# A change to a kernel

A Trainium2 kernel in raw Bass. Each change is traced through the code before it is run; then its result is given, and at the end why.

## The inputs

From the reference program:

~~~python
D_MODEL = 1024
BATCH = 1
SEQ = 256
DEPTH = 2
CHUNK = 64
N_META = 16
SB_HEADS = 8
SB_HEAD_DIM = 64
SB_WIDTH = SB_HEADS * SB_HEAD_DIM
CONV_CH = D_MODEL // 2
CONV_K = 31
D_FF = 2816
Q_BLOCK = 128
NORM_EPS = 1e-6
LN_EPS = 1e-5
IN_SIZES = [SB_WIDTH, SB_WIDTH, SB_WIDTH, CONV_CH, CONV_CH, D_MODEL, D_MODEL]
IN_SPLITS = [int(s) for s in np.cumsum(IN_SIZES)[:-1]]
IN_WIDTH = int(sum(IN_SIZES))
N_MIXERS = 4
RMS_EPS = 1e-6
D_FF_2 = ((8 * D_MODEL // 3 + 255) // 256) * 256
DA_HEAD_DIM = 64
DA_HEADS = D_MODEL // (2 * DA_HEAD_DIM)
DA_QBLOCK = 128
RT_HEADS = 4
RT_KEY_DIM = D_MODEL // RT_HEADS
RT_VAL_DIM = 2 * RT_KEY_DIM
RT_CHUNK = 128
SG_WIDTH = 3 * D_MODEL
SG_GROUPS = 8
SG_CHUNK = 128
LRU_WIDTH = ((4 * D_MODEL // 3 + 255) // 256) * 256
LRU_BLOCK = 128
LRU_BLOCKS = LRU_WIDTH // LRU_BLOCK
CONV_WIDTH = 4
RG_C = 8.0
_drawn_inputs = setup_inputs
def setup_inputs(seed=0):
    out = dict(first_inputs(seed))
    for name, value in second_inputs(seed + 1).items():
        if name != "x":
            out[name + "_2"] = value
    return out
def setup_inputs(seed=0):
    import zlib
    import numpy as np
    out = dict(_drawn_inputs(seed))
    spreads = {}
    factors = {'ffn1_norm_2': 3.791,
     'ffn2_norm_2': 5.923,
     'da_q_gain_2': 4.668,
     'da_k_gain_2': 5.247,
     'da_subln_2': 10.688,
     'rt_subln_2': 58.0}
    for name, (base, spread) in spreads.items():
        noise = np.random.default_rng([zlib.crc32(name.encode()), seed]).standard_normal(out[name].shape)
        drawn = base * np.exp(spread * noise) if base else spread * noise
        out[name] = __import__('jax').numpy.asarray(drawn.astype(out[name].dtype))
    for name, factor in factors.items():
        out[name] = (out[name] * factor).astype(out[name].dtype)
    return out
~~~

## The kernel

This version passes the check below. Parts that the changes do not touch are left out, as marked.

~~~python
import math
from contextlib import ExitStack
import numpy as np
import concourse.bass as bass
from concourse import mybir
D = 1024
KD = D // 128
META = 16
SEQ = 256
T = META + SEQ
FF = 2816
FT = FF // 128
# ... lines 13 to 15 left out
RING = 4
CONV_K = 31
CH = 4
SB_HEADS = 8
# ... lines 20 to 35 left out
def bases():
    out, p, p8, p11, a, f = [], 0, 0, 0, 0, 0
    for kind in PHASES:
        out.append(dict(P=p, P8=p8, P11=p11, A=a, F=f))
        for count, cols in STREAM[kind]:
            p += count
            if cols == K8:
                p8 += count
            else:
                p11 += count
        a += ACCS[kind]
        f += FT if kind == "ffn" else 0
    return out, p, p8, p11
BASE, PANELS, PANELS8, PANELS11 = bases()
COLS = [c for kind in PHASES for count, c in STREAM[kind] for _ in range(count)]
LN_EXP, SILU = "natural_log_exp_and_others", "silu_and_others"
def first_col(y):
    return 0 if y <= LAST_MIX else META
def u_base(y):
# ... lines 55 to 64 stand in the diff
    ALU = mybir.AluOpType
    ACT = mybir.ActivationFunctionType
    AX = mybir.AxisListType
    ctx = ExitStack()
    with ctx:
        def sb(name, shape, dt=f32, where=None):
            return (where or ctx).enter_context(nc.sbuf_tensor(name, shape, dt))
        def sem(name):
            return ctx.enter_context(nc.semaphore(name))
# ... lines 74 to 77 left out
        u_hi = sb("u_hi", [128, KD, T], f32r)
        u_lo = sb("u_lo", [128, KD, T], f32r)
        sq = sb("sq", [128, T])
# ... lines 81 to 83 left out
        rms_eps, ln_eps, one = (epsilons[:, i:i + 1] for i in range(3))
        consts = sb("consts", [128, 7, 128])
        mean_d, mean_512, mean_128, mean_64, ident, ones_f, tri_f = (consts[:, i, :] for i in range(7))
# ... lines 87 to 94 left out
        def conv_w(l, c, k):
            return sgain[:, (l * CH + c) * (CONV_K + 3) + k:(l * CH + c) * (CONV_K + 3) + k + 1]
# ... lines 97 to 107 left out
        with ExitStack() as area:
            proj = sb("proj", [128, 36, T], f32, area)
            cpad = sb("cpad", [128, CH, CPAD + T], f32, area)
            qk = sb("qk", [128, 16, T], f32r, area)
# ... lines 112 to 118 left out
            lk_lo = sb("lk_lo", [128, SW], f32r, area)
            at_hi = sb("at_hi", [128, 2, SW], f32r, area)
            at_lo = sb("at_lo", [128, 2, SW], f32r, area)
# ... lines 122 to 127 stand in the diff
            dsq = sb("dsq", [128, 2, SEQ], f32, area)
            drq = sb("drq", [128, 2, SEQ], f32, area)
            dn = sb("dn", [128, 2, SEQ], f32, area)
# ... lines 131 to 168 left out
        bank = [ctx.enter_context(nc.psum_tensor(f"bank{i}", [128, 512], f32)) for i in range(8)]
        NORM = bank[7]
        raw_loaded = [sem(f"raw_loaded{i}") for i in range(RING)]
        hi_ready, lo_ready, panel_used = sem("hi_ready"), sem("lo_ready"), sem("panel_used")
        a_evac = sem("a_evac")
        h_done, u_hi_ready, u_ready = sem("h_done"), sem("u_hi_ready"), sem("u_ready")
        sq_done, ssq_done = sem("sq_done"), sem("ssq_done")
        norm_full, log_done, R_ready, eps_set = (sem(s) for s in ("norm_full", "log_done", "R_ready", "eps_set"))
        silu_done, prod_done = sem("silu_done"), sem("prod_done")
        hid_hi_ready, hid_ready = sem("hid_hi_ready"), sem("hid_ready")
# ... lines 179 to 185 stand in the diff
        m_hi_ready, m_ready, gate_done = (sem(s) for s in ("m_hi_ready", "m_ready", "gate_done"))
        r2_log, d_ro_log, d_rq_log, r_ro_log = (
            sem(s) for s in ("r2_log", "d_ro_log", "d_rq_log", "r_ro_log"))
        qk_hi_ready, qk_ready, vt_full, v_hi_ready, v_ready = (
            sem(s) for s in ("qk_hi_ready", "qk_ready", "vt_full", "v_hi_ready", "v_ready"))
        z_full, az_done, e_done, l_done, nlk_done = (
            sem(s) for s in ("z_full", "az_done", "e_done", "l_done", "nlk_done"))
        ls_done, nlk_masked, lk_hi_ready, lk_ready, c_full = (
            sem(s) for s in ("ls_done", "nlk_masked", "lk_hi_ready", "lk_ready", "c_full"))
        arg_done, ex_done, ex_masked, at_hi_ready, at_ready = (
            sem(s) for s in ("arg_done", "ex_done", "ex_masked", "at_hi_ready", "at_ready"))
        o_full, ao_hi_ready, ao_ready = (sem(s) for s in ("o_full", "ao_hi_ready", "ao_ready"))
        d_sq_done, d_qksum, d_rq_done, d_n_done, d_n_hi, d_n_ready = (
            sem(s) for s in ("d_sq_done", "d_qksum", "d_rq_done", "d_n_done", "d_n_hi", "d_n_ready"))
        d_vt_full, d_v_hi, d_v_ready, d_s_full, d_sc_done, d_max_done = (
            sem(s) for s in ("d_vt_full", "d_v_hi", "d_v_ready", "d_s_full", "d_sc_done", "d_max_done"))
# ... lines 202 to 214 left out
        def win(y):
            return slice(first_col(y), T)
        def width(y):
            return T - first_col(y)
        def products(pe, out, slot, k, x_hi, x_lo, first, last):
            w_h, w_l = whi[:, slot, k * 128:k * 128 + 128], wlo[:, slot, k * 128:k * 128 + 128]
            pe.matmul(out, w_h, x_hi, start=first, stop=False)
            pe.matmul(out, w_h, x_lo, start=False, stop=False)
            return pe.matmul(out, w_l, x_hi, start=False, stop=last)
        def act_split(act, n, it=0):
            if not isinstance(it, int) or n < PANELS:
                act.wait_ge(raw_loaded[n % RING], 16 * (n // RING + 1) + 16 * it)
                if n >= RING:
                    act.wait_ge(panel_used, n - RING + 1 + RING * it)
                act.activation(whi[:, n % RING, 0:COLS[n]], raw[:, n % RING, 0:COLS[n]],
                               ACT.Copy).then_inc(hi_ready, 1)
# ... lines 231 to 235 left out
        def act_update(act, y, f):
# ... lines 237 to 239 left out
            act.activation(u_hi[:, f, win(y)], h[:, f, win(y)], ACT.Copy,
                           scale=gain[:, y, f:f + 1]).then_inc(u_hi_ready, 1)
# ... lines 242 to 248 left out
        def pool_update(pool, y):
            for f in range(KD):
# ... lines 251 to 256 left out
                else:
# ... lines 258 to 261 left out
                    pool.tensor_tensor(ssq[:, win(y)], ssq[:, win(y)], sq[:, win(y)],
                                       ALU.add).then_inc(ssq_done, 1)
        def norm_step(t):
            return 0 if t <= RT_HEADS else 1
        def pe_norm(pe, y):
# ... lines 267 to 269 left out
            pe.matmul(NORM[:, 0:width(y)], mean_d, ssq[:, win(y)],
                      start=True, stop=True).then_inc(norm_full, 1)
        def act_norm(act, y):
            act.preload_act_table_set(LN_EXP)
            act.wait_ge(norm_full, y + 1)
            act_rsqrt(act, R[:, win(y)], NORM[:, 0:width(y)], rms_eps, log_done, y + 1, R_ready)
        def act_rsqrt(act, out, src, eps, log_done, count, done):
# ... lines 277 to 282 stand in the diff
                half = KD // 2
                sp.dma_start(proj[:, half * i:half * i + half, :],
                             xT[D // 2 * i:D // 2 * (i + 1), :].rearrange("(f p) t -> p f t", p=128))\
                  .then_inc(x_loaded[i], 16)
            load_x(0)
            def panels(n0, count, src, d0, cols):
                def group(it, empty=False):
                    for j in range(RING):
                        n = n0 + j
                        if not empty:
                            sp.wait_ge(lo_ready, n - RING + 1 + RING * it)
                        sp.dma_start(raw[:, n % RING, 0:cols], src[d0 + j + RING * it, :, :])\
                          .then_inc(raw_loaded[n % RING], 16)
                        if empty and j == 0:
                            load_x(1)
                first = 1 if n0 == 0 else 0
                if first:
                    group(0, empty=True)
                with sp.Fori(first, count // RING) as it:
                    group(it)
# ... lines 303 to 317 left out
        def _(pe):
# ... lines 319 to 356 left out
            def mix(y, l):
                b = BASE[y]
                P, A = b["P"], b["A"]
                W2, N2 = win(y + 1), width(y + 1)
                flat = qk[:, :, :].rearrange("p a t -> p (a t)")
                def in_panel(j, it=0, cols=T):
                    pe.wait_ge(lo_ready, P + j + 1 + RING * it)
                    pe.wait_ge(a_evac, A + j - 3 + RING * it)
                    for k in range(KD):
                        if j == 0 and isinstance(it, int) and k in (0, KD - 2, KD - 1):
                            pe.wait_ge(u_ready, u_base(y) + (KD - 2 if k == 0 else k + 1))
                        mm = products(pe, bank[(A + j) % 4][:, 0:cols], (P + j) % RING, k, u_hi[:, k, T - cols:T],
                                      u_lo[:, k, T - cols:T], k == 0, k == KD - 1)
                    mm.then_inc(panel_used, 1)
                def scores(hd):
# ... lines 372 to 376 left out
                    for i, (s0, c0, w) in enumerate(S_TILES):
                        for n, (kt, qt) in enumerate(((0, 8), (0, 12), (4, 8))):
                            ks, qs = (kt + f) * T + s0, (qt + f) * T + s0
                            mm = pe.matmul(bank[6][:, c0:c0 + w], flat[rows, ks:ks + 128],
# ... lines 381 to 383 left out
                def transpose_v():
                    pe.wait_ge(a_evac, A + 20)
                    vf = proj[:, :, :].rearrange("p a t -> p (a t)")
                    for i, (bk, (s0, _, _)) in enumerate(zip((4, 5, 7), S_TILES)):
                        for f in range(4):
                            at = (V_SLOT + f) * T + s0
                            mm = pe.transpose(bank[bk][:, f * 128:f * 128 + 128], vf[:, at:at + 128], ident)
                        mm.then_inc(vt_full, 1)
                def suffix_sums(hd):
# ... lines 393 to 397 left out
                    for n, lk in enumerate((lk_hi, lk_lo)):
                        for i, (s0, c0, w) in enumerate(S_TILES):
                            for i2, (s2, c2, w2) in enumerate(S_TILES[i:]):
                                at = c0 + s2 - s0
                                mm = pe.matmul(bank[4][:, at:at + w2], (ones_r if i2 else tri_r)[:, :],
# ... lines 403 to 405 left out
                def weighted_values(hd):
# ... lines 407 to 409 left out
                    else:
                        pe.wait_ge(ao_ready, SB_HEADS * l + hd)
                    cols = slice(128 * (hd // 2), 128 * (hd // 2) + 128)
                    for i, (s0, c0, w) in enumerate(S_TILES):
                        for n, (vv, at) in enumerate(((v_hi, at_hi), (v_hi, at_lo), (v_lo, at_hi))):
                            mm = pe.matmul(bank[5][:, s0:T], vv[:, i, cols], at[:, hd % 2, c0:c0 + w],
                                           start=(i == 0 and n == 0), stop=(i == 2 and n == 2),
                                           skip_group_check=True)
                    mm.then_inc(o_full, 1)
                pe.wait_ge(const_r, 2)
                in_panel(0)
                pe_norm(pe, y)
                for j in range(1, 4):
                    in_panel(j)
                with pe.Fori(1, 5) as it:
                    for j in range(RING):
                        in_panel(j, it)
# ... lines 427 to 466 stand in the diff
                b = BASE[y]
                pe.wait_ge(lo_ready, b["P"] + j + 1)
                pe.wait_ge(a_evac, b["A"] + j - 1)
                for k in range(KD):
                    if j == 0 and k in (0, KD - 2, KD - 1):
                        pe.wait_ge(u_ready, u_base(y) + (KD - 2 if k == 0 else k + 1))
                    mm = products(pe, bank[j % 2][:, 0:SEQ], (b["P"] + j) % RING, k, u_hi[:, k, META:T],
                                  u_lo[:, k, META:T], k == 0, k == KD - 1)
                mm.then_inc(panel_used, 1)
            def da(y):
                b = BASE[y]
                def out_tiles(f0, f1, k0, k1):
                    if k0 == 0:
                        pe.wait_ge(a_evac, b["A"] + 24)
                    pe.wait_ge(d_y_ready, k1)
                    for f in range(f0, f1):
# ... lines 483 to 485 left out
                        for k in range(k0, k1):
                            first = f % 2 == 0 and k == 0
                            w_h, w_l = (w[:, n % RING, k * 128:k * 128 + 128] for w in (whi, wlo))
                            for i, (w, x) in enumerate(((w_h, dy_hi), (w_h, dy_lo), (w_l, dy_hi))):
                                mm = pe.matmul(bank[f // 2][:, SEQ * (f % 2):SEQ * (f % 2) + SEQ], w, x[:, k, :],
# ... lines 491 to 494 left out
                for t in range(DA_HEADS + 3):
# ... lines 496 to 499 left out
                    if t >= 3:
# ... lines 501 to 504 left out
                        for i, (c0, t0) in enumerate(((0, 0), (256, 128))):
                            for n, (vv, aa) in enumerate(((dv_hi, dT_hi), (dv_hi, dT_lo), (dv_lo, dT_hi))):
                                mm = pe.matmul(bank[3][:, t0:SEQ], vv[:, hd % 2, 128 * i:128 * i + 128],
# ... lines 508 to 510 left out
                    if 1 <= t <= DA_HEADS:
                        pe.wait_ge(a_evac, b["A"] + 3 * t)
                        for i in range(2):
                            mm = pe.transpose(bank[2][:, 128 * i:128 * i + 128],
# ... lines 515 to 632 left out
        def _(act):
# ... lines 634 to 654 left out
            def ffn(y):
                b, W = BASE[y], win(y)
                act_norm(act, y)
                def pair(it):
                    for p in range(2):
# ... lines 660 to 665 left out
                        act.activation(hid_hi[:, f, W], pr[:, p, W], ACT.Copy).then_inc(hid_hi_ready, 1)
# ... lines 667 to 669 left out
                for p in range(2):
                    f = FT - 2 + p
                    n = b["P"] + 2 * f
                    act.wait_ge(a_evac, b["A"] + 2 * f + 1)
                    act.activation(sl[:, p, W], gt[:, p, W], ACT.Silu).then_inc(silu_done, 1)
                    act_split(act, n + RING)
                    act_split(act, n + 1 + RING)
                    act.wait_ge(prod_done, b["F"] + f + 1)
                    act.activation(hid_hi[:, f, W], pr[:, p, W], ACT.Copy).then_inc(hid_hi_ready, 1)
                out_proj(y, b["P"] + 2 * FT, 2)
            def mix(y, l):
                b = BASE[y]
# ... lines 682 to 687 stand in the diff
                        act.wait_ge(a_evac, A + j + 1)
                        act.activation(proj[:, B_SLOT + j - 4, :], proj[:, B_SLOT + j - 4, :],
                                       ACT.Sigmoid).then_inc(b_gate, 1)
                    if 8 <= j < 16:
                        i = j - 8
# ... lines 693 to 699 stand in the diff
                        if t >= 1:
                            act.wait_ge(ls_done, H + t)
                        act.activation(ez[:, :], bank[6][:, 0:SW], ACT.Abs).then_inc(az_done, 1)
                        act.wait_ge(az_done, H + t + 1)
# ... lines 704 to 717 stand in the diff
                            act.activation(v_hi[:, i, :], bank[bk][:, :], ACT.Copy).then_inc(v_hi_ready, 1)
                    if t < SB_HEADS:
                        act.wait_ge(nlk_masked, H + t + 1)
                        if t >= 1:
                            act.wait_ge(c_full, H + t)
                        act.activation(lk_hi[:, :], nlk[:, :], ACT.Copy).then_inc(lk_hi_ready, 1)
                    if 1 <= t <= SB_HEADS:
# ... lines 725 to 761 stand in the diff
                        act.wait_ge(m_done, KD * l + f + 1)
                        act.activation(qk[:, f, W2], proj[:, G_SLOT + f, W2], ACT.Copy).then_inc(m_hi_ready, 1)
                out_proj(y, P + 44, 1)
            def da(y):
                b = BASE[y]
                P, A = b["P"], b["A"]
                act_norm(act, y)
                for t in range(DA_HEADS + 3):
                    if 2 <= t <= DA_HEADS + 1:
                        act.wait_ge(d_nmax, t - 1)
                        for i, (c0, w) in enumerate(((0, 128), (128, 256))):
                            for m in range(2):
                                j = 2 * i + m
                                act.activation(dp[:, m, c0:c0 + w], dsc[:, m, c0:c0 + w], ACT.Exp,
                                               bias=dst[:, 4 + j:5 + j], accum_out=dst[:, 8 + j:9 + j])\
# ... lines 777 to 808 left out
            def rt(y):
                b = BASE[y]
                P, A = b["P"], b["A"]
# ... lines 812 to 871 left out
        def _(dve):
# ... lines 873 to 889 left out
            def out_proj(y, n0, per_tile, factor, N, sources=None):
                W = win(y if N == width(y) else y + 1)
# ... lines 892 to 904 left out
            def ffn(y):
                b, N, W = BASE[y], width(y), win(y)
                def tile(n, g, F, f, p, it, last):
# ... lines 908 to 914 left out
                    dve.wait_ge(a_evac, g + 2 + it4)
                    dve.tensor_tensor(pr[:, p, W], sl[:, p, W], up[:, p, W], ALU.mult).then_inc(prod_done, 1)
                    dve_split(dve, n + 1 + RING, it)
                    dve.wait_ge(hid_hi_ready, F + 1 + it2)
                    dve.tensor_tensor(hid_lo[:, f, W], pr[:, p, W], hid_hi[:, f, W], ALU.subtract)\
                       .then_inc(hid_ready, 1)
                dve.wait_ge(R_ready, y + 1)
                with dve.Fori(0, FT // 2 - 1) as it:
                    for p in range(2):
                        tile(b["P"] + 2 * p, b["A"] + 2 * p, b["F"] + p, 2 * it + p, p, it, False)
                for p in range(2):
                    f = FT - 2 + p
                    tile(b["P"] + 2 * f, b["A"] + 2 * f, b["F"] + f, f, p, 0, True)
                out_proj(y, b["P"] + 2 * FT, 2, 0.5, N)
            def mix(y, l):
# ... lines 930 to 938 stand in the diff
                    cols = T if j < 20 else N2
                    src, dst = bank[(A + j) % 4][:, 0:cols], proj[:, PLACE[j], T - cols:T]
                    if 8 <= j < 12:
                        dve.scalar_tensor_tensor(out=dst, in0=src, scalar=64 ** -0.5, in1=R[:, :],
                                                 op0=ALU.mult, op1=ALU.mult).then_inc(a_evac, 1)
# ... lines 944 to 965 stand in the diff
                    if 5 <= j < 9:
                        c = j - 5
                        dve.wait_ge(b_gate, CH * l + c + 1)
                        dve.wait_ge(pad_done, l + 1)
                        dve.tensor_tensor(cpad[:, c, CPAD:CPAD + T], proj[:, B_SLOT + c, :],
                                          proj[:, A_SLOT + c, :], ALU.mult).then_inc(cin_done, 1)
                    if 9 <= j < 17:
                        i = j - 9
                        hi, lo = (8 + i, 12 + i) if i < 4 else (i - 4, i)
                        dve.wait_ge(qk_hi_ready, 8 * l + i + 1)
# ... lines 976 to 982 stand in the diff
                        hd = t - 3
                        rows = slice(64 * (hd % 2), 64 * (hd % 2) + 64)
# ... lines 985 to 992 stand in the diff
                            dve.tensor_tensor(v_lo[:, i, :], bank[bk][:, :], v_hi[:, i, :],
                                              ALU.subtract).then_inc(v_ready, 1)
                    if t < SB_HEADS:
# ... lines 996 to 999 left out
                            dve.wait_ge(arg_done, H + t - 1)
                        dve.scalar_tensor_tensor(out=nlk[:, :], in0=bank[6][:, 0:SW], scalar=0.0, in1=ez[:, :],
# ... lines 1002 to 1008 stand in the diff
                        if t >= 2:
# ... lines 1010 to 1055 stand in the diff
                        dve.tensor_tensor(qk[:, KD + f, W2], proj[:, G_SLOT + f, W2], qk[:, f, W2],
                                          ALU.subtract).then_inc(m_ready, 1)
                out_proj(y, P + 44, 1, 1.0, N2)
            def da(y):
                b = BASE[y]
                P, A, W = b["P"], b["A"], win(y)
# ... lines 1062 to 1064 left out
                def read_out(j, dst):
                    dve.wait_ge(panel_used, P + j + 1)
                    dve.tensor_tensor(dst, bank[j % 2][:, 0:SEQ], R[:, W], ALU.mult).then_inc(a_evac, 1)
                    dve_split(dve, P + j + RING)
# ... lines 1069 to 1136 left out
            def rt(y):
                b = BASE[y]
                P, A, W = b["P"], b["A"], win(y)
# ... lines 1140 to 1228 left out
        def _(pool):
# ... lines 1230 to 1236 left out
            for y, kind in enumerate(PHASES):
                if kind in ("mix", "da", "rt"):
                    pool.wait_ge(panel_used, BASE[y]["P"])
# ... lines 1240 to 1242 left out
                    pool.dma_start(dst[:, :], cst[:, at:at + w]).then_inc(table_loaded, 16)
                    tables += 1
                if kind == "mix":
# ... lines 1246 to 1265 stand in the diff
SMALLS = 2 * CH * (CONV_K + 3) + 3 + 16
CONST_LOADS = 3
def tables():
# ... lines 1269 to 1272 left out
    parts += [(np.arange(w)[None, :] - p > 0) for _, _, w in S_TILES]
# ... lines 1274 to 1278 left out
def kernel(**inputs):
# ... lines 1280 to 1284 left out
    def panels(w, tiles):
        K, F = w.shape
        parts = K // 128 // tiles
        return w.reshape(parts, tiles, 128, F // 128, 128).transpose(3, 0, 2, 1, 4)            .reshape(F // 128 * parts, 128, tiles * 128)
    def pairs(w):
        q = panels(w, 4)
        return q.reshape(q.shape[0] // 2, 2, 128, 512).transpose(0, 2, 1, 3).reshape(-1, 128, 1024)
    p8, p11 = [], []
    def feed_forward(gate, up, down):
        p8.append(_np.stack([panels(gate, 8), panels(up, 8)], 1).reshape(-1, 128, K8))
        p11.append(panels(down, HALF))
# ... lines 1296 to 1303 stand in the diff
        feed_forward(w[:, :FF], w[:, FF:], x["ffn1_w_out_2"][l])
        if l == 0:
            w = panels(x["da_w_in_2"][0], 8)
            p8.append(w.reshape(3, DA_HEADS, 128, K8).transpose(1, 0, 2, 3).reshape(24, 128, K8))
            p8.append(panels(x["da_w_out_2"][0], 8))
        else:
            w = panels(x["rt_w_in_2"][0], 8)
            order = [t for h in range(RT_HEADS) for t in (2 * h, 2 * h + 1, 8 + 2 * h, 9 + 2 * h, *range(16 + 4 * h, 20 + 4 * h))]
            p8.append(w[order + list(range(32, 48))])
            p8.append(panels(x["rt_w_out_2"][0], 8))
# ... lines 1314 to 1340 left out
~~~

## The check

Each version is built for the chip and then run in the instruction-level simulator with its race detector on. The run must end, and the outputs must be finite and agree with the reference within bounds. A version can fail by a data race, a semaphore race, a deadlock, NaN or inf, wrong values, a read of memory that it has not written, or a refusal by the build. The simulator fills memory that was never written with NaN and refuses most reads of bytes that still belong to an earlier tile.

## Change 1, to the kernel above

~~~diff
--- before.py
+++ after.py
@@ -55,10 +55,16 @@
     return KD * (y if y <= FINAL else y - 1)
 S_TILES = [(0, 0, T), (128, T, T - 128), (256, T + T - 128, T - 256)]
 SW = S_TILES[2][1] + S_TILES[2][2]
-PLACE = list(range(12, 20)) + list(range(4, 12)) + list(range(0, 4)) + list(range(20, 36))
+PLACE = [*range(12, 20), *range(4, 12), *range(0, 4), *range(28, 36), *range(20, 28)]
 A_SLOT, B_SLOT, V_SLOT, Q_SLOT, K_SLOT, G_SLOT = 12, 16, 0, 4, 8, 20
 CPAD = CONV_K - 1
-TAPS_AT = 5
+DVE_CONV, DVE_TAPS, DVE_HEAD_TAPS = (0, 1), 2, 3
+POOL_CONV, POOL_TAPS, POOL_HEAD_TAPS = (2, 3), 3, 2
+TAP_RING = 4
+GATES_AT = [1] * 12 + [1, 0] * 4
+def gate_panels(half):
+    n = sum(GATES_AT[:half])
+    return range(20 + n, 20 + n + GATES_AT[half]) if half < len(GATES_AT) else range(0)
 def build(nc, w8, w11, xT, small, cst, lam, outT):
     f32 = mybir.dt.float32
     f32r = mybir.dt.float32r
@@ -122,6 +128,7 @@
             ao_hi = sb("ao_hi", [128, 4, T], f32r, area)
             ao_lo = sb("ao_lo", [128, 4, T], f32r, area)
             smask = sb("smask", [128, SW], f32, area)
+            tprod = sb("tprod", [128, TAP_RING, T], f32, area)
         with ExitStack() as area:
             dist = sb("dist", [128, 384], f32, area)
             dqk = sb("dqk", [128, 2, 2, SEQ], f32, area)
@@ -179,7 +186,8 @@
         gain_loaded, const_loaded, const_r = (sem(s) for s in ("gain_loaded", "const_loaded", "const_r"))
         x_loaded = [sem(f"x_loaded{i}") for i in range(2)]
         lam_step, lam_exp, table_loaded, stored = (sem(s) for s in ("lam_step", "lam_exp", "table_loaded", "stored"))
-        pad_done, b_gate, cin_done, tap_done = (sem(s) for s in ("pad_done", "b_gate", "cin_done", "tap_done"))
+        pad_done, b_gate, cin_done, tap_done, tap_product, pool_tap_done = (
+            sem(s) for s in ("pad_done", "b_gate", "cin_done", "tap_done", "tap_product", "pool_tap_done"))
         ysum_step, mu_full, yc_done, ysq_done = (sem(s) for s in ("ysum_step", "mu_full", "yc_done", "ysq_done"))
         var_full, r2_done, yn_done, ysilu = (sem(s) for s in ("var_full", "r2_done", "yn_done", "ysilu"))
         co_hi_ready, co_ready, m_done = (sem(s) for s in ("co_hi_ready", "co_ready", "m_done"))
@@ -277,6 +285,8 @@
             act.activation(out, src, ACT.Ln, bias=eps).then_inc(log_done, 1)
             act.wait_ge(log_done, count)
             act.activation(out, out, ACT.Exp, scale=-0.5).then_inc(done, 1)
+        def pool_tap(i):
+            return POOL_CONV[i % len(POOL_CONV)], i // len(POOL_CONV)
         @block.sync
         def _(sp):
             def load_x(i):
@@ -427,40 +437,43 @@
                 for t in range(SB_HEADS + 2):
                     if t < SB_HEADS:
                         scores(t)
-                        in_panel(20 + 2 * t, cols=N2)
+                    for j in gate_panels(2 * t):
+                        in_panel(j, cols=N2)
                     if t == 0:
                         transpose_v()
+                    if t == SB_HEADS:
+                        pe.wait_ge(ysum_step, 3 * (l + 1))
+                        pe.matmul(bank[7][:, 0:N2], mean_512, sq[:, W2], start=True, stop=True).then_inc(mu_full, 1)
                     if 1 <= t <= SB_HEADS:
                         suffix_sums(t - 1)
-                    if t < SB_HEADS:
-                        in_panel(21 + 2 * t, cols=N2)
+                    for j in gate_panels(2 * t + 1):
+                        in_panel(j, cols=N2)
+                    if t == SB_HEADS + 1:
+                        pe.wait_ge(ysq_done, CH * (l + 1))
+                        for c in range(CH):
+                            mm = pe.matmul(bank[6][:, 0:N2], mean_512, cpad[:, c, CPAD:CPAD + N2],
+                                           start=(c == 0), stop=(c == CH - 1))
+                        mm.then_inc(var_full, 1)
                     if t >= 2:
                         weighted_values(t - 2)
-                pe.wait_ge(ysum_step, 3 * (l + 1))
-                pe.matmul(bank[7][:, 0:N2], mean_512, sq[:, W2], start=True, stop=True).then_inc(mu_full, 1)
                 for part in range(2):
-                    x_hi, x_lo = ((ao_hi, ao_lo), (u_hi, u_lo))[part]
                     for p in range(4):
                         n = P + 36 + 4 * part + p
                         pe.wait_ge(lo_ready, n + 1)
                         if p == 0:
                             if part == 0:
+                                pe.wait_ge(co_ready, CH * (l + 1))
+                            else:
                                 pe.wait_ge(ao_ready, SB_HEADS * (l + 1))
-                            else:
-                                pe.wait_ge(co_ready, CH * (l + 1))
                         for ff in range(2):
                             g = A + 36 + 8 * part + 2 * p + ff
                             pe.wait_ge(a_evac, g - 3)
                             for k in range(4):
-                                mm = products(pe, bank[g % 4][:, 0:N2], n % RING, 4 * ff + k, x_hi[:, k, W2],
-                                              x_lo[:, k, W2], k == 0, k == 3)
+                                x_hi, x_lo = ((qk[:, k, W2], qk[:, KD + k, W2]),
+                                              (ao_hi[:, k, W2], ao_lo[:, k, W2]))[part]
+                                mm = products(pe, bank[g % 4][:, 0:N2], n % RING, 4 * ff + k, x_hi,
+                                              x_lo, k == 0, k == 3)
                         mm.then_inc(panel_used, 1)
-                        if part == 0 and p == 1:
-                            pe.wait_ge(ysq_done, CH * (l + 1))
-                            for c in range(CH):
-                                mm = pe.matmul(bank[6][:, 0:N2], mean_512, cpad[:, c, CPAD:CPAD + N2],
-                                               start=(c == 0), stop=(c == CH - 1))
-                            mm.then_inc(var_full, 1)
                 out_proj(y, P + 44, 1, KD, lambda k: (qk[:, k, W2], qk[:, KD + k, W2]), m_ready,
                          KD * (l + 1), N2)
             def in_panel2(y, j):
@@ -682,6 +695,21 @@
                 P, A, H = b["P"], b["A"], SB_HEADS * l
                 W2, N2 = win(y + 1), width(y + 1)
                 act_norm(act, y)
+                f0, taps, first = T - N2, len(POOL_CONV) * CONV_K, len(POOL_CONV)
+                state = {"tap": first}
+                def tap_products(count):
+                    for i in range(state["tap"], min(state["tap"] + count, taps)):
+                        c, k = pool_tap(i)
+                        if i < 2 * first:
+                            act.wait_ge(cin_done, CH * l + c + 1)
+                        m = i - first
+                        if m >= TAP_RING:
+                            act.wait_ge(pool_tap_done, taps * l + i - TAP_RING + 1)
+                        elif l > 0:
+                            act.wait_ge(pool_tap_done, taps * l)
+                        act.activation(tprod[:, m % TAP_RING, W2], cpad[:, c, f0 + k:k + T], ACT.Copy,
+                                       scale=conv_w(l, c, k)).then_inc(tap_product, 1)
+                        state["tap"] = i + 1
                 for j in range(20):
                     act_split(act, P + j + RING)
                     if 4 <= j < 8:
@@ -693,7 +721,12 @@
                         act.wait_ge(a_evac, A + j + 1)
                         act.activation(qk[:, 8 + i if i < 4 else i - 4, :], proj[:, PLACE[j], :],
                                        ACT.Copy).then_inc(qk_hi_ready, 1)
+                    if j >= 9:
+                        tap_products(POOL_TAPS)
                 act.preload_act_table_set(LN_EXP)
+                def co_hi(c):
+                    act.wait_ge(ysilu, CH * l + c + 1)
+                    act.activation(qk[:, c, W2], proj[:, A_SLOT + c, W2], ACT.Copy).then_inc(co_hi_ready, 1)
                 for t in range(SB_HEADS + 3):
                     if t < SB_HEADS:
                         act.wait_ge(z_full, H + t + 1)
@@ -704,14 +737,15 @@
                         act.activation(ez[:, :], ez[:, :], ACT.Exp, scale=-1.0).then_inc(e_done, 1)
                         act.wait_ge(e_done, H + t + 1)
                         act.activation(ez[:, :], ez[:, :], ACT.Ln, bias=one).then_inc(l_done, 1)
+                        tap_products(POOL_HEAD_TAPS)
                     if t >= 3:
                         hd = t - 3
                         rows = slice(64 * (hd % 2), 64 * (hd % 2) + 64)
                         act.wait_ge(o_full, H + hd + 1)
                         act.activation(ao_hi[rows, hd // 2, :], bank[5][rows, 0:T], ACT.Copy)\
                            .then_inc(ao_hi_ready, 1)
-                    if t < SB_HEADS:
-                        act_split(act, P + 20 + 2 * t + RING)
+                    for j in gate_panels(2 * t):
+                        act_split(act, P + j + RING)
                     if t == 0:
                         for i, bk in enumerate((4, 5, 7)):
                             act.wait_ge(vt_full, 3 * l + i + 1)
@@ -725,37 +759,40 @@
                         act.wait_ge(arg_done, H + t)
                         act.activation(ex[:, :], ex[:, :], ACT.Exp).then_inc(ex_done, 1)
                     if t < SB_HEADS:
-                        act_split(act, P + 21 + 2 * t + RING)
+                        tap_products(POOL_HEAD_TAPS)
+                    if t == SB_HEADS:
+                        for c in range(CH):
+                            act.wait_ge(yc_done, CH * l + c + 1)
+                            act.activation(cpad[:, c, CPAD:CPAD + N2], proj[:, A_SLOT + c, W2], ACT.Square)\
+                               .then_inc(ysq_done, 1)
+                    for j in gate_panels(2 * t + 1):
+                        act_split(act, P + j + RING)
                     if 1 <= t <= SB_HEADS:
                         hd = t - 1
                         act.wait_ge(ex_masked, H + hd + 1)
                         if hd >= 2:
                             act.wait_ge(o_full, H + hd - 1)
                         act.activation(at_hi[:, hd % 2, :], ex[:, :], ACT.Copy).then_inc(at_hi_ready, 1)
-                    if t in (4, 8):
-                        eight = proj[:, G_SLOT + 2 * (t - 4):G_SLOT + 2 * t, W2]
-                        act.wait_ge(a_evac, A + 20 + 2 * t)
-                        act.activation(eight, eight, ACT.Sigmoid).then_inc(gate_done, 1)
-                        act.preload_act_table_set(LN_EXP)
-                for c in range(CH):
-                    act.wait_ge(yc_done, CH * l + c + 1)
-                    act.activation(cpad[:, c, CPAD:CPAD + N2], proj[:, A_SLOT + c, W2], ACT.Square)\
-                       .then_inc(ysq_done, 1)
-                act_split(act, P + 36 + RING)
-                act_split(act, P + 37 + RING)
-                act.wait_ge(var_full, l + 1)
-                act_rsqrt(act, sq[:, W2], bank[6][:, 0:N2], ln_eps, r2_log, l + 1, r2_done)
-                for c in range(CH):
-                    act.wait_ge(yn_done, CH * l + c + 1)
-                    act.activation(proj[:, A_SLOT + c, W2], proj[:, A_SLOT + c, W2], ACT.Silu,
-                                   scale=conv_w(l, c, CONV_K + 1), bias=conv_w(l, c, CONV_K + 2))\
-                       .then_inc(ysilu, 1)
-                    act.wait_ge(ysilu, CH * l + c + 1)
-                    if c == 0:
-                        act.wait_ge(panel_used, P + 36)
-                    act.activation(u_hi[:, c, W2], proj[:, A_SLOT + c, W2], ACT.Copy).then_inc(co_hi_ready, 1)
-                act_split(act, P + 38 + RING)
-                act_split(act, P + 39 + RING)
+                    if t == SB_HEADS + 1:
+                        act.wait_ge(var_full, l + 1)
+                        act_rsqrt(act, sq[:, W2], bank[6][:, 0:N2], ln_eps, r2_log, l + 1, r2_done)
+                        act.preload_act_table_set(SILU)
+                        for c in range(CH):
+                            act.wait_ge(yn_done, CH * l + c + 1)
+                            act.activation(proj[:, A_SLOT + c, W2], proj[:, A_SLOT + c, W2], ACT.Silu,
+                                           scale=conv_w(l, c, CONV_K + 1), bias=conv_w(l, c, CONV_K + 2))\
+                               .then_inc(ysilu, 1)
+                            if c > 0:
+                                co_hi(c - 1)
+                        co_hi(CH - 1)
+                    if t in (4, 10):
+                        g0, count = (G_SLOT + KD, 28) if t == 4 else (G_SLOT, 36)
+                        act.wait_ge(a_evac, A + count)
+                        act.activation(proj[:, g0:g0 + KD, W2], proj[:, g0:g0 + KD, W2], ACT.Sigmoid).then_inc(gate_done, 1)
+                        if t == 4:
+                            act.preload_act_table_set(LN_EXP)
+                for p in range(4):
+                    act_split(act, P + 36 + p + RING)
                 for p in range(4):
                     act_split(act, P + 40 + p + RING)
                     for f in (2 * p, 2 * p + 1):
@@ -930,9 +967,7 @@
                 b = BASE[y]
                 P, A, H = b["P"], b["A"], SB_HEADS * l
                 W2, N2 = win(y + 1), width(y + 1)
-                f0 = T - N2
                 cacc = proj[:, A_SLOT:A_SLOT + CH, :]
-                taps = CH * CONV_K
                 state = {"tap": 0}
                 def read_out(j):
                     dve.wait_ge(panel_used, P + j + 1)
@@ -944,22 +979,20 @@
                     else:
                         dve.tensor_tensor(dst, src, R[:, T - cols:T], ALU.mult).then_inc(a_evac, 1)
                     dve_split(dve, P + j + RING)
-                def conv_taps(count):
-                    for _ in range(count):
-                        i = state["tap"]
-                        if i == taps:
-                            return
-                        state["tap"] += 1
-                        c, k = i % CH, i // CH
+                def taps(count):
+                    total, f0 = len(DVE_CONV) * CONV_K, T - N2
+                    for i in range(state["tap"], min(state["tap"] + count, total)):
+                        c, k = DVE_CONV[i % len(DVE_CONV)], i // len(DVE_CONV)
                         if k == 0:
                             dve.wait_ge(cin_done, CH * l + c + 1)
                             dve.tensor_scalar(cacc[:, c, W2], cpad[:, c, f0:T], conv_w(l, c, 0),
                                               conv_w(l, c, CONV_K), ALU.mult, ALU.add).then_inc(tap_done, 1)
                         else:
-                            dve.wait_ge(tap_done, taps * l + i - CH + 1)
+                            dve.wait_ge(tap_done, total * l + i - len(DVE_CONV) + 1)
                             dve.scalar_tensor_tensor(out=cacc[:, c, W2], in0=cpad[:, c, f0 + k:k + T],
                                                      scalar=conv_w(l, c, k), in1=cacc[:, c, W2],
                                                      op0=ALU.mult, op1=ALU.add).then_inc(tap_done, 1)
+                        state["tap"] = i + 1
                 dve.wait_ge(R_ready, y + 1)
                 for j in range(20):
                     read_out(j)
@@ -976,7 +1009,7 @@
                         dve.tensor_tensor(qk[:, lo, :], proj[:, PLACE[8 + i], :], qk[:, hi, :],
                                           ALU.subtract).then_inc(qk_ready, 1)
                     if j >= 9:
-                        conv_taps(TAPS_AT)
+                        taps(DVE_TAPS)
                 for t in range(SB_HEADS + 3):
                     par = t % 2
                     if t >= 3:
@@ -985,8 +1018,8 @@
                         dve.wait_ge(ao_hi_ready, H + hd + 1)
                         dve.tensor_tensor(ao_lo[rows, hd // 2, :], bank[5][rows, 0:T], ao_hi[rows, hd // 2, :],
                                           ALU.subtract).then_inc(ao_ready, 1)
-                    if t < SB_HEADS:
-                        read_out(20 + 2 * t)
+                    for j in gate_panels(2 * t):
+                        read_out(j)
                     if t == 0:
                         for i, bk in enumerate((4, 5, 7)):
                             dve.wait_ge(v_hi_ready, 3 * l + i + 1)
@@ -1002,7 +1035,7 @@
                                                  op0=ALU.max, op1=ALU.add).then_inc(nlk_done, 1)
                         dve.scalar_tensor_tensor(out=ls[:, par, :], in0=bank[6][:, 0:SW], scalar=0.0,
                                                  in1=ez[:, :], op0=ALU.min, op1=ALU.subtract).then_inc(ls_done, 1)
-                        conv_taps(TAPS_AT)
+                        taps(DVE_HEAD_TAPS)
                     if 1 <= t <= SB_HEADS:
                         dve.wait_ge(c_full, H + t)
                         dve.wait_ge(ls_done, H + t)
@@ -1010,46 +1043,50 @@
                             dve.wait_ge(at_ready, H + t - 1)
                         dve.tensor_tensor(ex[:, :], ls[:, 1 - par, :], bank[4][:, 0:SW],
                                           ALU.subtract).then_inc(arg_done, 1)
+                    if t == SB_HEADS:
+                        assert state["tap"] == len(DVE_CONV) * CONV_K
+                        dve.wait_ge(mu_full, l + 1)
+                        dve.wait_ge(tap_done, len(DVE_CONV) * CONV_K * (l + 1))
+                        dve.wait_ge(pool_tap_done, len(POOL_CONV) * CONV_K * (l + 1))
+                        for c in range(CH):
+                            dve.tensor_tensor(cacc[:, c, W2], cacc[:, c, W2], bank[7][:, 0:N2], ALU.subtract)\
+                               .then_inc(yc_done, 1)
+                    for j in gate_panels(2 * t + 1):
+                        read_out(j)
                     if t < SB_HEADS:
-                        read_out(21 + 2 * t)
                         dve.wait_ge(lk_hi_ready, H + t + 1)
                         dve.tensor_tensor(lk_lo[:, :], nlk[:, :], lk_hi[:, :], ALU.subtract).then_inc(lk_ready, 1)
-                        conv_taps(TAPS_AT)
+                        taps(DVE_HEAD_TAPS)
                     if 1 <= t <= SB_HEADS:
                         dve.wait_ge(at_hi_ready, H + t)
                         dve.tensor_tensor(at_lo[:, 1 - par, :], ex[:, :], at_hi[:, 1 - par, :],
                                           ALU.subtract).then_inc(at_ready, 1)
-                assert state["tap"] == taps
-                dve.wait_ge(mu_full, l + 1)
-                for c in range(CH):
-                    dve.wait_ge(tap_done, taps * (l + 1))
-                    dve.tensor_tensor(cacc[:, c, W2], cacc[:, c, W2], bank[7][:, 0:N2], ALU.subtract).then_inc(yc_done, 1)
-                def attn_out(p):
+                    if t == SB_HEADS + 1:
+                        dve.wait_ge(r2_done, l + 1)
+                        for c in range(CH):
+                            dve.wait_ge(yc_done, CH * l + c + 1)
+                            dve.tensor_tensor(cacc[:, c, W2], cacc[:, c, W2], sq[:, W2], ALU.mult).then_inc(yn_done, 1)
+                        for c in range(CH):
+                            dve.wait_ge(co_hi_ready, CH * l + c + 1)
+                            dve.tensor_tensor(qk[:, KD + c, W2], cacc[:, c, W2], qk[:, c, W2],
+                                              ALU.subtract).then_inc(co_ready, 1)
+                for p in range(4):
                     dve.wait_ge(panel_used, P + 36 + p + 1)
                     for f in (2 * p, 2 * p + 1):
+                        gate = proj[:, G_SLOT + KD + f, W2]
                         dve.wait_ge(gate_done, 2 * l + 1)
-                        dve.tensor_tensor(proj[:, G_SLOT + f, W2], proj[:, G_SLOT + f, W2],
-                                          bank[(A + 36 + f) % 4][:, 0:N2], ALU.mult).then_inc(a_evac, 1)
+                        dve.tensor_tensor(gate, gate, bank[(A + 36 + f) % 4][:, 0:N2], ALU.mult).then_inc(a_evac, 1)
                     dve_split(dve, P + 36 + p + RING)
-                attn_out(0)
-                attn_out(1)
-                dve.wait_ge(r2_done, l + 1)
-                for c in range(CH):
-                    dve.wait_ge(yc_done, CH * l + c + 1)
-                    dve.tensor_tensor(cacc[:, c, W2], cacc[:, c, W2], sq[:, W2], ALU.mult).then_inc(yn_done, 1)
-                for c in range(CH):
-                    dve.wait_ge(co_hi_ready, CH * l + c + 1)
-                    dve.tensor_tensor(u_lo[:, c, W2], cacc[:, c, W2], u_hi[:, c, W2], ALU.subtract).then_inc(co_ready, 1)
-                attn_out(2)
-                attn_out(3)
                 for p in range(4):
                     dve.wait_ge(panel_used, P + 40 + p + 1)
+                    dve.wait_ge(gate_done, 2 * l + 2)
                     for f in (2 * p, 2 * p + 1):
-                        gc, m = proj[:, G_SLOT + KD + f, W2], proj[:, G_SLOT + f, W2]
-                        dve.wait_ge(gate_done, 2 * l + 2)
-                        dve.tensor_tensor(gc, gc, bank[(A + 44 + f) % 4][:, 0:N2], ALU.mult).then_inc(a_evac, 1)
+                        m = proj[:, G_SLOT + f, W2]
+                        dve.tensor_tensor(m, m, bank[(A + 44 + f) % 4][:, 0:N2], ALU.mult).then_inc(a_evac, 1)
+                    for f in (2 * p, 2 * p + 1):
+                        m = proj[:, G_SLOT + f, W2]
                         dve.wait_ge(a_evac, A + 44 + f + 1)
-                        dve.tensor_tensor(m, m, gc, ALU.add).then_inc(m_done, 1)
+                        dve.tensor_tensor(m, m, proj[:, G_SLOT + KD + f, W2], ALU.add).then_inc(m_done, 1)
                     dve_split(dve, P + 40 + p + RING)
                     for f in (2 * p, 2 * p + 1):
                         dve.wait_ge(m_hi_ready, KD * l + f + 1)
@@ -1246,20 +1283,42 @@
                     l, H, W2 = layer, SB_HEADS * layer, win(y + 1)
                     layer += 1
                     pool.memset(cpad[:, :, 0:CPAD], 0.0).then_inc(pad_done, 1)
+                    state = {"tap": 0}
+                    def taps(count):
+                        total, first = len(POOL_CONV) * CONV_K, len(POOL_CONV)
+                        for i in range(state["tap"], min(state["tap"] + count, total)):
+                            c, k = pool_tap(i)
+                            acc = proj[:, A_SLOT + c, W2]
+                            if k == 0:
+                                pool.wait_ge(cin_done, CH * l + c + 1)
+                                pool.tensor_scalar(acc, cpad[:, c, T - width(y + 1):T], conv_w(l, c, 0),
+                                                   conv_w(l, c, CONV_K), ALU.mult, ALU.add).then_inc(pool_tap_done, 1)
+                            else:
+                                pool.wait_ge(tap_product, (total - first) * l + i - first + 1)
+                                pool.wait_ge(pool_tap_done, total * l + i - first + 1)
+                                pool.tensor_tensor(acc, acc, tprod[:, (i - first) % TAP_RING, W2], ALU.add)\
+                                    .then_inc(pool_tap_done, 1)
+                            state["tap"] = i + 1
+                    taps(len(POOL_CONV) + POOL_TAPS * 11)
                     pool.wait_ge(table_loaded, 16 * tables)
                     for t in range(SB_HEADS + 1):
                         if t < SB_HEADS:
                             pool.wait_ge(nlk_done, H + t + 1)
                             pool.tensor_tensor(nlk[:, :], nlk[:, :], smask[:, :], ALU.mult).then_inc(nlk_masked, 1)
+                            taps(POOL_HEAD_TAPS)
                         if t >= 1:
                             pool.wait_ge(ex_done, H + t)
                             pool.tensor_tensor(ex[:, :], ex[:, :], smask[:, :], ALU.mult).then_inc(ex_masked, 1)
-                    pool.wait_ge(tap_done, CH * CONV_K * (l + 1))
-                    for c in range(1, CH):
-                        if c > 1:
-                            pool.wait_ge(ysum_step, 3 * l + c - 1)
-                        pool.tensor_tensor(sq[:, W2], sq[:, W2] if c > 1 else proj[:, A_SLOT, W2],
-                                           proj[:, A_SLOT + c, W2], ALU.add).then_inc(ysum_step, 1)
+                            taps(POOL_HEAD_TAPS)
+                        if t == SB_HEADS - 1:
+                            assert state["tap"] == len(POOL_CONV) * CONV_K
+                            pool.wait_ge(pool_tap_done, len(POOL_CONV) * CONV_K * (l + 1))
+                            pool.wait_ge(tap_done, len(DVE_CONV) * CONV_K * (l + 1))
+                            for c in range(1, CH):
+                                if c > 1:
+                                    pool.wait_ge(ysum_step, 3 * l + c - 1)
+                                pool.tensor_tensor(sq[:, W2], sq[:, W2] if c > 1 else proj[:, A_SLOT, W2],
+                                                   proj[:, A_SLOT + c, W2], ALU.add).then_inc(ysum_step, 1)
                 if y + 1 < len(PHASES):
                     pool_update(pool, y + 1)
 GAINS = len(PHASES) * KD
@@ -1296,8 +1355,8 @@
     for l in range(2):
         feed_forward(x["ffn1_w_gate"][l], x["ffn1_w_up"][l], x["ffn1_w_down"][l])
         w = panels(x["w_in"][l], 8)
-        p8.append(w[[*range(12, 20), *range(0, 12), *range(20, 36)]])
-        p8.extend([pairs(x["w_attn_out"][l]), pairs(x["w_conv_out"][l]), panels(x["w_out"][l], 8)])
+        p8.append(w[[*range(12, 20), *range(0, 12), *range(28, 36), *range(20, 28)]])
+        p8.extend([pairs(x["w_conv_out"][l]), pairs(x["w_attn_out"][l]), panels(x["w_out"][l], 8)])
         feed_forward(x["ffn2_w_gate"][l], x["ffn2_w_up"][l], x["ffn2_w_down"][l])
     for l in range(2):
         w = x["ffn1_w_in_2"][l]
~~~

### Trace

1. The diff, in order.
   - Constants: PLACE swaps slots 28..35 and 20..27 for panels 20..35; GATES_AT and gate_panels are new; conv channels 0,1 go to DVE and 2,3 to Pool.
   - `tprod` [128,4,T] f32 joins the mix area; semaphores tap_product and pool_tap_done are added, with helper `pool_tap`.
   - PE: gate panels follow gate_panels; the mean matmul (bank 7) moves to t=8 and the variance (bank 6) to t=9; the conv output projection precedes attention and reads qk instead of u.
   - ACT: tap products into tprod; Square, rsqrt, Silu and co_hi move into t=8,9; sigmoids move to t=4 and t=10.
   - DVE: 62 taps; mean subtraction at t=8, normalisation at t=9; output gating reordered.
   - Pool: taps for channels 2,3, and ysum at the end of t=7.
   - Host: weight order.

2. Gate schedule. `GATES_AT = [1] * 12 + [1, 0] * 4` has 20 entries summing to 16. Halves 0..11 give panels 20..31; halves 12, 14, 16, 18 give 32, 33, 34, 35. PE's last t is 9, half 19, empty; ACT and DVE at t=10 get `range(0)`. ACT splits P+24..P+39 in that same order, then `P + 36 + p + RING` gives 40..43. Ring order is unbroken.

3. Do the gates land under the right name? Host order puts original columns 28..35 (conv gate, formerly slots G_SLOT+KD) first, and PLACE sends panels 20..27 to slots 28..35. Part 0 multiplies G_SLOT+KD by the conv product, whose weights now come first through `pairs(x["w_conv_out"][l])`. The t=4 sigmoid waits A+28, all of panels 20..27, and covers 28..35; t=10 waits A+36 and covers 20..27. gate_done reaches 2l+1 and 2l+2, the values awaited. The mapping is consistent.

4. Tap counts.
   - DVE: 11 trips of 2 = 22, then 6 per head; 58 after t=5, 61 and 62 within t=6.
   - Pool: 2+33 = 35, then 2 at t=0 and 4 per later head; 61 after t=6, 62 at t=7's first call.
   - ACT: starts at 2, 33 products bring it to 35, then 4 per head; 59 after t=5, 62 in t=6.

   Both asserts hold.

5. The tprod ring. ACT writes slot m%4, m=i-2, after `act.wait_ge(pool_tap_done, taps * l + i - TAP_RING + 1)`. For i=6, m=4, the wait is 3: taps 0, 1, 2 done, and tap 2 used m=0, the same slot. For i=61 the wait is 58, so tap 57 (m=55, slot 3) is done, and m=59 is slot 3. For l=1 and m<4 the wait is 62, all of layer 0. Pool waits 60l+i-1, exactly product i; its accumulator wait `total * l + i - first + 1` is 1 for i=2, tap 0 of the same channel. Each of these semaphores has one incrementing engine, so a different increment cannot meet a wait.

6. Can the ring deadlock across heads? Pool's first 35 taps need products 2..34, all issued by ACT in j=9..19; those need cin_done for channels 2,3, from DVE at j=7,8, behind b_gate from ACT j=6,7. At t=0 ACT issues 35,36 (waiting for taps 31,32), and after nlk_masked 37,38 (taps 33,34). At t=1, products 39,40 wait for taps 35,36, which Pool does after nlk at t=0. Products 41,42 wait for taps 37,38, after Pool's nlk at t=1, whose DVE source waits for ACT's l_done, already issued. At t=2, products 43,44 wait for taps 39,40, which follow ex_done of ACT t=1. The pattern repeats through t=6. No cycle.

7. Deadlock at t=8,9. PE's mean waits ysum_step, which Pool gives after ex_done H+7 (ACT t=7, from suffix_sums(6) at PE t=7) and DVE's tap_done 62(l+1) at t=6. PE next runs suffix_sums(7); DVE takes c_full, then mu_full, then yc; ACT does Exp, then Square on yc_done, then waits ex_masked, which Pool gives after ex_done H+8. At t=9 PE runs panel 35, variance, weighted_values(7). ACT needs o_full H+7 (PE t=8), the split of P+39 (panel 35 used), var_full. DVE needs ao_hi_ready from ACT t=9, panel 35, then r2_done. PE's printed wait on ao_ready H+7 is met by DVE's first act at t=9. At t=10 ACT's copy follows o_full H+8. All can advance.

8. Is cpad still being read when Square overwrites it? DVE reads are covered by its own tap_done wait, and Pool's k=0 reads and ACT's product reads by pool_tap_done, since each tap waits for its product. Square waits yc_done, issued after both. The pad columns read by ACT come from Pool's memset, ordered by DVE's pad_done wait before cin_done.

9. Does qk lose live data? co_hi writes qk[0..3] and DVE writes qk[8..11] at t=9, while scores read qk up to head 7. ACT took z_full H+8 at t=7, and DVE's write follows co_hi_ready. Later, m_hi overwrites qk[0] only after m_done, which follows panel_used P+41, set after every part 0 matmul. Safe.

10. Banks. Bank 7 held transposed v until v_lo was read at t=0; the mean comes at t=8, behind the ysum chain, which includes DVE's tap_done in t=6, later on DVE's FIFO than v_lo. The Trainium skill's PSUM page makes an unsynchronised same-bank access an error; yc reads wait mu_full. Bank 6's last readers are ACT Abs and DVE nlk/ls at t=7; variance waits ysq_done, behind yc_done at t=8. The next bank 6 write follows r2's consumer chain through co_ready. No collision.

11. sq is written by Pool, read by PE, then by ACT's rsqrt only after var_full, later on PE than the mean. DVE's yn waits r2_done; Silu waits yn_done, co_hi waits ysilu, and DVE's low part waits co_hi_ready. In-place cacc accesses each have a semaphore, as the VectorE page requires for same-engine read-after-write.

12. Pool and DVE write disjoint proj slots: 14,15 against 12,13. Pool's first write to slot 14 waits cin_done 4l+3, after cpad's source read. Pool's ysum waits both tap semaphores, and DVE's subtraction waits pool_tap_done too.

13. Legality. tensor_scalar and tensor_tensor on Pool touch only SBUF; the Pool accumulation avoids a three-operand form. ACT Copy with an AP scale already occurs as `scale=gain[:, y, f:f + 1]`. conv_w's bytes: DVE reads them after cin_done too, but its load wait stands in lines left out; Pool and ACT hang on the same cin_done. The Trainium skill says Copy sits in every table set; sigmoid at t=10 is called without preload, as the removed t=4,8 calls were.

14. Space. tprod adds 4*272*4 = 4352 bytes per partition to one of several overlapping areas. Other buffers of that area and of the fixed part are left out, so the total cannot be formed; the printed ones do not rule out a tight fit. Aliasing with other phases: ACT's first tprod write follows norm_full and cin_done; the end of use is fixed by pool_tap_done through DVE's yc_done.

15. Final dataflow. Part 1 forms m = gate*attention, waits `a_evac, A + 44 + f + 1`, and adds the conv product from G_SLOT+KD, evacuated earlier. u is no longer overwritten, so late gate panels at t=8,9 read true u. Values agree up to rounding of product then add.

16. No fault found. The riskiest access is ACT's reuse of tprod slots, closed by `act.wait_ge(pool_tap_done, taps * l + i - TAP_RING + 1)`. What remains is the unseen space total and unseen load waits. The forecast is a pass.

Verdict before the run: it passes the check (chance of passing: 82 in 100).

### Result

The version passed the check.

## Why change 1 passed

A near version was refused by the build:

~~~text
ValueError: I-16075: Engine Pool is invalid for TensorScalarPtr instruction. Must be DVE. A scalar_tensor_tensor runs only on the Vector engine (DVE), and the compiler refuses the program. Use nc.vector.scalar_tensor_tensor
  line 1244, in build: @block.gpsimd
  line 1268, in _: taps(POOL_TAPS)
  line 1267, in taps: conv_taps(pool, y, l, state, POOL_CONV, count, pool_tap_done)
  line 298, in conv_taps: eng.scalar_tensor_tensor(out=acc, in0=cpad[:, c, f0 + k:k + T], scalar=conv_w(l, c, k),
~~~

From that version to this one (the hunks that bear on the fault; 7 others are left out):

~~~diff
--- before.py
+++ after.py
@@ -284,19 +286,6 @@
             act.wait_ge(log_done, count)
             act.activation(out, out, ACT.Exp, scale=-0.5).then_inc(done, 1)
-        def conv_taps(eng, y, l, state, tiles, count, done):
-            taps, W2 = len(tiles) * CONV_K, win(y + 1)
-            f0 = first_col(y + 1)
-            for i in range(state["tap"], min(state["tap"] + count, taps)):
-                c, k = tiles[i % len(tiles)], i // len(tiles)
-                acc = proj[:, A_SLOT + c, W2]
-                if k == 0:
-                    eng.wait_ge(cin_done, CH * l + c + 1)
-                    eng.tensor_scalar(acc, cpad[:, c, f0:T], conv_w(l, c, 0), conv_w(l, c, CONV_K),
-                                      ALU.mult, ALU.add).then_inc(done, 1)
-                else:
-                    eng.wait_ge(done, taps * l + i - len(tiles) + 1)
-                    eng.scalar_tensor_tensor(out=acc, in0=cpad[:, c, f0 + k:k + T], scalar=conv_w(l, c, k),
-                                             in1=acc, op0=ALU.mult, op1=ALU.add).then_inc(done, 1)
-                state["tap"] = i + 1
+        def pool_tap(i):
+            return POOL_CONV[i % len(POOL_CONV)], i // len(POOL_CONV)
         @block.sync
         def _(sp):
@@ -707,4 +696,19 @@
                 W2, N2 = win(y + 1), width(y + 1)
                 act_norm(act, y)
+                f0, taps, first = T - N2, len(POOL_CONV) * CONV_K, len(POOL_CONV)
+                state = {"tap": first}
+                def tap_products(count):
+                    for i in range(state["tap"], min(state["tap"] + count, taps)):
+                        c, k = pool_tap(i)
+                        if i < 2 * first:
+                            act.wait_ge(cin_done, CH * l + c + 1)
+                        m = i - first
+                        if m >= TAP_RING:
+                            act.wait_ge(pool_tap_done, taps * l + i - TAP_RING + 1)
+                        elif l > 0:
+                            act.wait_ge(pool_tap_done, taps * l)
+                        act.activation(tprod[:, m % TAP_RING, W2], cpad[:, c, f0 + k:k + T], ACT.Copy,
+                                       scale=conv_w(l, c, k)).then_inc(tap_product, 1)
+                        state["tap"] = i + 1
                 for j in range(20):
                     act_split(act, P + j + RING)
@@ -1265,6 +1286,19 @@
                     state = {"tap": 0}
                     def taps(count):
-                        conv_taps(pool, y, l, state, POOL_CONV, count, pool_tap_done)
-                    taps(POOL_TAPS)
+                        total, first = len(POOL_CONV) * CONV_K, len(POOL_CONV)
+                        for i in range(state["tap"], min(state["tap"] + count, total)):
+                            c, k = pool_tap(i)
+                            acc = proj[:, A_SLOT + c, W2]
+                            if k == 0:
+                                pool.wait_ge(cin_done, CH * l + c + 1)
+                                pool.tensor_scalar(acc, cpad[:, c, T - width(y + 1):T], conv_w(l, c, 0),
+                                                   conv_w(l, c, CONV_K), ALU.mult, ALU.add).then_inc(pool_tap_done, 1)
+                            else:
+                                pool.wait_ge(tap_product, (total - first) * l + i - first + 1)
+                                pool.wait_ge(pool_tap_done, total * l + i - first + 1)
+                                pool.tensor_tensor(acc, acc, tprod[:, (i - first) % TAP_RING, W2], ALU.add)\
+                                    .then_inc(pool_tap_done, 1)
+                            state["tap"] = i + 1
+                    taps(len(POOL_CONV) + POOL_TAPS * 11)
                     pool.wait_ge(table_loaded, 16 * tables)
                     for t in range(SB_HEADS + 1):
~~~

The easiest place to break is Pool's multiply-accumulate on conv channels 2 and 3. In the near version, `conv_taps` took its engine as an argument, and for every k above 0 it called `eng.scalar_tensor_tensor(out=acc, in0=cpad[:, c, f0 + k:k + T], scalar=conv_w(l, c, k),` with Pool as `eng`. The build refused it: "A scalar_tensor_tensor runs only on the Vector engine (DVE)". That rule comes from the message.

Here DVE alone keeps that instruction. ACT forms the product with `act.activation(tprod[:, m % TAP_RING, W2], cpad[:, c, f0 + k:k + T], ACT.Copy,`, scaled by `conv_w(l, c, k)`, and Pool only adds: `pool.tensor_tensor(acc, acc, tprod[:, (i - first) % TAP_RING, W2], ALU.add)`. Pool keeps `tensor_scalar` for k = 0, a form the passing build accepted.

The split adds a hand-over between engines. Pool waits for tap_product 60l + i - 1, exactly product i. Within a layer, ACT reuses a slot only after `act.wait_ge(pool_tap_done, taps * l + i - TAP_RING + 1)`: product i = 6 (m = 4, slot 0) waits for 3 taps, the third of which read m = 0. Without that wait ACT could overwrite a product not yet added (not run).

The trace in hindsight. The forecast was right. Step 13 decided the legality: "the Pool accumulation avoids a three-operand form", the very form the near version was refused for, though the step cited no rule for it. Steps 4 to 6 closed the new hand-over; their counts recompute to 62 taps per engine per layer and 60 products. Step 14 left the space total open and step 13 the load of `conv_w`'s bytes, both on left-out lines; step 7 rested partly on the left-out opening of `weighted_values`. The build settles the space doubt, and the clean simulated run found no fault in the others. The pass settles nothing about the chip.

To carry over. When work moves from DVE to Pool, check that each instruction form is allowed on Pool, `scalar_tensor_tensor` above all. If the work is split over two engines instead, recount the product wait and the slot-reuse wait of the ring between them.
